# A change to a kernel

A Trainium2 kernel in raw Bass. Each change is traced through the code before it is run; then its result is given, and at the end why.

## The inputs

From the reference program:

~~~python
D_MODEL = 2048
BATCH = 1
SEQ = 256
DEPTH = 1
MIX_WIDTH = D_MODEL
RWKV_WIDTH = MIX_WIDTH // 2
RWKV_HEAD = 64
RWKV_HEADS = RWKV_WIDTH // RWKV_HEAD
DECAY_LORA = 64
AAA_LORA = 64
GATE_LORA = 160
RWKV_LN_EPS = 64e-5
ATT_WIDTH = MIX_WIDTH - RWKV_WIDTH
ATT_HEAD = 128
ATT_HEADS = ATT_WIDTH // ATT_HEAD
ATT_KV_HEADS = 2
IDX_HEADS = 16
IDX_HEAD = 64
TOPK_MAX = 256
Q_BLOCK = 128
ROPE_THETA = 500000.0
N_MEM = 256
CROSS_HEADS = 4
CROSS_HEAD = 128
D_FF = 4 * D_MODEL
NORM_EPS = 1e-5
RWKV_SPLITS = (RWKV_WIDTH, RWKV_WIDTH, RWKV_WIDTH, DECAY_LORA, AAA_LORA, GATE_LORA)
ATT_SPLITS = (ATT_WIDTH, ATT_KV_HEADS * ATT_HEAD, ATT_KV_HEADS * ATT_HEAD,
              IDX_HEADS * IDX_HEAD, IDX_HEAD, IDX_HEADS)
RWKV_COLS = sum(RWKV_SPLITS)
ATT_COLS = sum(ATT_SPLITS)
IN_COLS = RWKV_COLS + ATT_COLS
CHUNK = 64
N_META = 16
HEAD_DIM = 128
SB_HEADS = 8
FOX_HEADS = 8
SB_WIDTH = SB_HEADS * HEAD_DIM
FOX_WIDTH = FOX_HEADS * HEAD_DIM
MIX_WIDTH_2 = SB_WIDTH + FOX_WIDTH
def setup_inputs(seed=0):
    out = dict(first_inputs(seed))
    for name, value in second_inputs(seed + 1).items():
        if name != "x":
            out[name + "_2"] = value
    return out
def setup_inputs(seed=0):
    import zlib
    import numpy as np
    out = dict(_drawn_inputs(seed))
    spreads = {}
    factors = {'lnx_w': 3.428,
     'lnx_b': 3.432,
     'norm_cross': 7.908,
     'norm_mem': 5.568,
     'fox_q_gain_2': 5.643,
     'fox_k_gain_2': 6.148,
     'sb_out_gain_2': 8.11,
     'fox_out_gain_2': 13.262,
     'norm_ffn_2': 7.985}
    for name, (base, spread) in spreads.items():
        noise = np.random.default_rng([zlib.crc32(name.encode()), seed]).standard_normal(out[name].shape)
        drawn = base * np.exp(spread * noise) if base else spread * noise
        out[name] = jnp.asarray(drawn.astype(out[name].dtype))
    for name, factor in factors.items():
        out[name] = (out[name] * factor).astype(out[name].dtype)
    return out
~~~

## The kernel

This version passes the check below. Parts that the changes do not touch are left out, as marked.

~~~python
import numpy as np
import concourse.bass as bass
from concourse import mybir
from concourse.alu_op_type import AluOpType as ALU
from contextlib import ExitStack
FP32 = mybir.dt.float32
I32 = mybir.dt.int32
U32 = mybir.dt.uint32
FP32R = mybir.dt.float32r
ACT = mybir.ActivationFunctionType
AX = mybir.AxisListType.X
P = 128
D = 2048
SEQ = 256
TILES = SEQ // P
META = 16
CTX = META + SEQ
SLABS = D // P
# ... lines 19 to 23 left out
A_W, A_HEAD, A_HEADS, A_KV = 1024, 128, 8, 2
I_HEADS, I_HEAD = 16, 64
# ... lines 26 to 29 left out
HEADS2, HEAD2 = 8, 128
W2 = HEADS2 * HEAD2
C_IN = 7 * W2 + HEADS2
E_HEADS, E_TOP, N_KEYS = 8, 16, 128
# ... lines 34 to 43 left out
CHUNK = 512
SLOTS = 4
SLOT_SLABS = 2
PARTS = 4
AHEAD = 3
NEG = -1.0e30
TAKEN = -3.0e38
E_HALF = 0.6065306597126334
TWO_PI_HI = 6.28125
# ... lines 53 to 66 stand in the diff
    def slab(self, i, c, n):
        return i * (self.per_body * self.slabs) + (self.slab0 + c * self.slabs + n)
    def tile(self, i, c, j):
        t = c * self.tiles + j
        return t % SLOTS, i * self.turns + (self.turn0 + t // SLOTS + 1)
def lay_out(products):
    turn, slab, used = 0, 0, [0] * 8
    for g in products:
        g.turn0, g.slab0, g.used0 = turn, slab, list(used)
# ... lines 76 to 78 left out
class Chain:
    def __init__(self, eng, sem):
        self.eng, self.sem, self.n = eng, sem, 0
# ... lines 82 to 86 left out
def build(nc, A, out):
    with ExitStack() as ctx:
# ... lines 89 to 95 left out
        XN, RING = SLABS * CTX, SLOTS * SLOT_SLABS * CHUNK
# ... lines 97 to 101 left out
        for name, off, n in (("w_hi", RING, PARTS * CHUNK), ("w_lo", RING + PARTS * CHUNK, PARTS * CHUNK),
# ... lines 103 to 107 left out
            if n:
                parts[off] = ctx.enter_context(nc.sbuf_tensor(name, [P, n], FP32R))
# ... lines 110 to 139 left out
        ident = take(P)
# ... lines 141 to 149 left out
        gains = take(7, SLABS)
        small = take(552)
        assert top[0] == X0
        xT = (part_at(X0, SLABS, CTX), part_at(X0 + XN, SLABS, CTX))
# ... lines 154 to 156 left out
        bank = lambda k: acc[:, k, :]
        ssum, var, rstd = small[:, 0:4], small[:, 4:8], small[:, 8:12]
# ... lines 159 to 240 left out
        pinv = small[:, 381:389].rearrange("p (b j) -> p b j", j=2)
        z = base
        sqT = at(z, HEADS2, SEQ); z += HEADS2 * SEQ
        skT = at(z, HEADS2, CTX); z += HEADS2 * CTX
        sv = at(z, TILES, W2); z += TILES * W2
        sv_meta = at(z, W2); z += W2
# ... lines 247 to 250 left out
        fgate = at(z, TILES, W2); z += TILES * W2
        vT = at(z, HEADS2, CTX); z += HEADS2 * CTX
        merged = at(z, TILES, D); z += TILES * D
        xn2 = merged
        ones = at(z, P); z += P
        prob2 = at(z, 3, CTX); z += 3 * CTX
        probT2 = at(z, 2, 3 * P); z += 6 * P
# ... lines 258 to 265 left out
        sq_k, sq_q = flat(merged)[:, 0:HEADS2 * CTX], flat(fgate)
        FOX_PIECES = [(flat(fkT)[:, a:min(a + CHUNK, HEADS2 * CTX)], sq_k[:, a:min(a + CHUNK, HEADS2 * CTX)], 1)
                      for a in range(0, HEADS2 * CTX, CHUNK)]
        FOX_PIECES += [(flat(fqT)[:, a:a + CHUNK], sq_q[:, a:a + CHUNK], 0) for a in range(0, D, CHUNK)]
        K_PIECES = len(FOX_PIECES) - D // CHUNK
        spare = stick.rearrange("p a b c -> p (a b c)")
# ... lines 272 to 277 stand in the diff
        gain_row = at(z, D); z += D
        pqT = at(z, 2 * E_HEADS, SEQ); z += 2 * E_HEADS * SEQ
        subk = at(z, 2 * E_HEADS, P); z += 2 * E_HEADS * P
        subkT = at(z, 2 * E_HEADS, P); z += 2 * E_HEADS * P
# ... lines 282 to 300 left out
        junk = scores[:, 0]
        diag = at(diag_at, 2, 4, P)
        EXPERT_PHASES = [(t, table) for t in range(TILES) for table in ("peer_u_2", "peer_v_2")]
        G = {}
        w = lambda n: A[n][0]
        for g in (
# ... lines 307 to 311 left out
            Product("mix", w("w_mix_out"), D, 0, [CHUNK] * 4, True, 2),
            Product("cross_q", w("w_q_cross"), D, 0, [CHUNK], False, 1),
            Product("cross_o", w("w_o_cross"), C_W, 0, [CHUNK] * 4, True, 4),
            Product("up0", w("w_up"), D, 0, [CHUNK] * (FF // CHUNK // 2), False, 2),
            Product("down0", w("w_down"), FF // 2, 0, [CHUNK] * 4, True, 2, 0, SEQ),
            Product("up1", w("w_up"), D, FF // 2, [CHUNK] * (FF // CHUNK // 2), False, 2),
            Product("down1", w("w_down"), FF // 2, 0, [CHUNK] * 4, True, 4, 0, SEQ, FF // 2),
# ... lines 319 to 327 stand in the diff
        ):
            G[g.name] = g
        lay_out(list(G.values()))
        following = dict(zip(list(G)[:-1], list(G)[1:]))
# ... lines 332 to 334 left out
        acc_free = [sem(f"acc_free{i}") for i in range(8)]
        def chunk_done(eng, g, c, i=0):
            eng.wait_ge(slab_used, g.slab(i, c, g.slabs - 1) + PARTS + 1)
        n_groups = {"x": 8, "mem": 8, "mixed": 8, "cross": 8, "o": 2, "mlp": 8, "meta": 4, "mix2": 8, "fox": 4, "sb": 4, "ffn": 8}
        g0, n0 = {}, 0
# ... lines 340 to 354 left out
        s_tr, s_xh, s_xT = sem("transposed"), sem("x_hi_ready"), sem("xT_ready")
# ... lines 356 to 396 left out
        s_tanh, s_sig, s_lt, s_lT = sem("tanh_done"), sem("gate_sigmoid"), sem("lora_turned"), sem("loraT_ready")
        s_zd, s_ad, s_gd, s_cd = sem("z_done"), sem("a_done"), sem("g_done"), sem("c_done")
# ... lines 399 to 403 left out
            "y_rooted", "lnx_loaded", "y_var", "y_sd", "y_rwkv", "out_written"))
        a_S, a_sm, a_pr, a_T, a_PT, a_O, a_done = (sem(n) for n in (
            "scores_done", "max_ready", "prob_ready", "prob_turned", "probT_ready", "output_done", "output_read"))
# ... lines 407 to 417 stand in the diff
        s_meta, s_c2, s_vt, s_vr, s_lg, s_lf0, s_lf1, s_lf2, s_ct, s_cc = (sem(n) for n in (
            "meta_loaded", "const2_ready", "values_turned", "values_read", "logits_done", "logits_biased", "logits_log",
            "cum_ready", "cum_turned", "cum_column"))
        s_fs, s_fp, s_fr, s_fn, s_l, s_fg, s_mg, s_erow = (sem(n) for n in (
# ... lines 422 to 431 left out
        def _(sp):
            def stream(g):
                rows = g.w.rearrange("(s p) n -> p s n", p=P)
                def body(i):
                    for c in range(g.per_body):
                        width = g.widths[c]
                        for j in range(g.tiles):
# ... lines 439 to 441 left out
                            cols = bass.ds(i * (g.per_body * CHUNK) + g.col0 + c * CHUNK, width)
# ... lines 443 to 465 left out
        def _(pool):
# ... lines 467 to 474 left out
            def rests(*names):
                for name in names:
                    g = G[name]
                    def body(i):
                        for c in range(g.per_body):
                            width = g.widths[c]
                            for s in range(g.slabs):
                                slot, k = g.tile(i, c, s // SLOT_SLABS)[0], s % PARTS
                                pool.wait_ge(hi_ready, g.slab(i, c, s) + 1)
                                pool.tensor_tensor(w_lo[:, k, 0:width], ring[:, slot, s % SLOT_SLABS, 0:width],
                                                   w_hi[:, k, 0:width].bitcast(FP32), ALU.subtract).then_inc(lo_ready, 1)
                    loop(pool, g.bodies, body)
# ... lines 487 to 568 left out
            rests("mix", "cross_q", "cross_o", "up0", "down0", "up1", "down1")
            for k in range(8):
                pool.wait_ge(acc_free[k], G["fox_kv"].used0[k] + 1)
            pool.dma_start(w_logit, A["w_in_2"][0].rearrange("(s p) n -> p s n", p=P)[:, :, 7 * W2:C_IN]).then_inc(s_meta, 16)
# ... lines 573 to 579 stand in the diff
            for phase, (t, table) in enumerate(EXPERT_PHASES):
                for j in range(P):
                    n, r = j // 4 % 4, phase * 8 + j // 16
                    if j % 32 == 0:
# ... lines 584 to 591 left out
        def _(act):
            step = Chain(act, s_act)
            def norm_start(name, src, rows=P, xn=xn):
                act.activation(xn[0:rows, 0], src(0), ACT.Square, accum_out=ssum[0:rows, 0:1]).then_inc(s_ss, 1)
            def norm_finish(name, src, rows=P, xn=xn):
                tiles = norm_tiles[name]
                act.wait_ge(s_var, norm_no[name] + 1)
                act.activation(rstd[0:rows, 0:tiles], var[0:rows, 0:tiles], ACT.Sqrt).then_inc(s_sd, 1)
                act.wait_ge(s_rstd, norm_no[name] + 1)
                if name != "final":
                    act.activation(xn[0:rows, 0], src(0), ACT.Copy, scale=var[0:rows, 0:1]).then_inc(s_xn, 1)
# ... lines 603 to 605 left out
            def hi(g, i, c, s, width=None):
                width = width or g.widths[min(c, len(g.widths) - 1)]
                slot, turn = g.tile(i, c, s // SLOT_SLABS)
                if s % SLOT_SLABS == 0:
                    act.wait_ge(tile_full[slot], 16 * turn)
                act.wait_ge(slab_used, g.slab(i, c, s) + 1)
                act.activation(w_hi[:, s % PARTS, 0:width], ring[:, slot, s % SLOT_SLABS, 0:width], ACT.Copy).then_inc(hi_ready, 1)
            def round_and_read(g, read=lambda i, c: None, before_last=None, between={}):
                def chunk(i, c, last):
                    for s in range(AHEAD, g.slabs):
                        hi(g, i, c, s)
                        if (c, s) in between:
                            between[c, s]()
                    for s in range(AHEAD):
                        if not last:
                            hi(g, i, c + 1, s)
                        elif g.name in following:
                            hi(G[following[g.name]], 0, 0, s)
                        if (c + 1, s) in between:
                            between[c + 1, s]()
                    read(i, c)
                def body(i):
                    for c in range(g.per_body):
                        chunk(i, c, False)
                if g.bodies > 1:
                    loop(act, g.bodies - 1, body)
                if before_last:
                    before_last()
                for c in range(g.per_body):
                    chunk(g.bodies - 1, c, c == g.per_body - 1)
            def round_turned(name, dst, gain, rows=P, tiles=TILES, slabs=SLABS, off=META, some=None, slab0=0, quarter=None):
                for t in some or range(tiles):
                    for k in range(slabs // 4) if quarter is None else (quarter,):
                        group = g0[name] + t * (slabs // 4) + k
                        act.wait_ge(s_tr, group + 1)
                        src = bank(4 + group % 4)[:, 0:4 * rows].rearrange("p (s c) -> p s c", s=4)
                        cols = slice(off + t * P, off + t * P + rows)
                        if gain is None:
                            act.activation(dst[:, 4 * k:4 * k + 4, cols], src, ACT.Copy).then_inc(s_xh, 1)
                            continue
                        for j in range(4):
                            last = act.activation(dst[:, 4 * k + j, cols], src[:, j], ACT.Copy,
                                                  scale=gains[:, gain, slab0 + 4 * k + j:slab0 + 4 * k + j + 1])
                        last.then_inc(s_xh, 1)
            def reader(g, put):
                def read(i, c):
                    chunk_done(act, g, c, i)
                    for t in range(TILES):
                        k = 2 * (c % 2) + t
                        put(t, i, c, bank(k)[:, 0:g.widths[c]]).then_inc(acc_free[k], 1)
                return read
# ... lines 657 to 810 left out
            def read_cq(i, c):
                chunk_done(act, G["cross_q"], 0)
                for f in range(4):
                    act.activation(cqT[:, f], bank(f)[:, 0:SEQ], ACT.Copy, scale=C_HEAD ** -0.5).then_inc(acc_free[f], 1)
# ... lines 815 to 819 left out
            for k in range(8):
                act.wait_ge(acc_free[k], G["up0"].used0[k] + 1)
            norm_rows("mlp", lambda t: h[:, t])
            act.dma_start(final_gain, A["norm_final"].partition_broadcast(P)).then_inc(s_fgain, 16)
            act.dma_start(hmeta[0:META], A["meta_tokens_2"]).then_inc(s_hm, 16)
# ... lines 825 to 833 left out
            for k in range(8):
                act.wait_ge(acc_free[k], G["fox_kv"].used0[k] + 1)
# ... lines 836 to 838 left out
            round_turned("mix2", xT[0], 4)
            def reader_T(name, dsts, width, scale=1.0):
                g = G[name]
                def read(i, c):
# ... lines 843 to 849 stand in the diff
            def reader_packed(name, dst, scale=1.0):
                g = G[name]
                def read(i, c):
                    chunk_done(act, g, c, i)
                    for k in range(2):
                        b = 2 * (c % 2) + k
                        act.activation(flat(dst)[:, (2 * c + k) * CHUNK:(2 * c + k + 1) * CHUNK], bank(b),
                                       ACT.Copy, scale=scale).then_inc(acc_free[b], 1)
                return read
            def read_values(v, v_meta, n, n0, b):
                rows = P if n < TILES else META
# ... lines 861 to 866 stand in the diff
                act.wait_ge(s_lf0, 1)
                step(act.activation(logf[0:HEADS2, 1], logf[0:HEADS2, 0], ACT.Abs))
                act.preload_act_table_set("natural_log_exp_and_others")
                step(act.activation(logf[0:HEADS2, 1], logf[0:HEADS2, 1], ACT.Exp, scale=-1.0))
                act.activation(logf[0:HEADS2, 1], logf[0:HEADS2, 1], ACT.Ln, bias=1.0).then_inc(s_lf1, 1)
            def fox_roots(i):
                n = FOX_PIECES[i][0].shape[-1]
                act.wait_ge(s_fp, i + 1)
                if i >= 4:
                    act.wait_ge(s_fn, i - 3)
                act.activation(fox_root[:, i % 4, 0:n], bank(piece_bank(i))[:, 0:n], ACT.Sqrt,
                               scale=1.0 / HEAD2, bias=eps_col).then_inc(s_fr, 1)
# ... lines 879 to 886 left out
            def stick_log(m):
                act.wait_ge(a_S, m + 1)
                act.wait_ge(a_sm, m - 2)
# ... lines 890 to 893 left out
            def two_exps(m):
                act.wait_ge(a_sm, m + 1)
                act.wait_ge(a_done, m - 3)
                act.wait_ge(a_T, m - 2)
                pr = prob2[:, m % 3, 0:two_nk(m)]
                if m < M_SB:
                    act.activation(pr, pr, ACT.Exp, bias=nmax[:, m % 3, 0:1], accum_out=psums[:, m % 4, 0:1]).then_inc(a_pr, 1)
                else:
                    act.activation(pr, stick[:, m % 3, 1, 0:two_nk(m)], ACT.Exp).then_inc(a_pr, 1)
            def two_blocks(m):
# ... lines 904 to 911 stand in the diff
                if 0 <= k - 1 < 16:
                    two_exps(m0 + k - 1)
                if 0 <= k - 2 < 16:
# ... lines 915 to 954 stand in the diff
                    act.activation(subkT[:, 4 * k:4 * k + 4], bank(4 + k).rearrange("p (j c) -> p j c", j=4), ACT.Copy).then_inc(s_skT, 1)
            round_and_read(G["out2_sb"], between={(2, 5): read_subkeys})
            for k in range(8):
                act.wait_ge(acc_free[k], G["query"].used0[k] + 1)
            norm_rows("ffn", lambda t: h[:, t], P, xn3)
            round_turned("ffn", xT[0], 6)
            def read_scores(c):
                act.wait_ge(s_sp, c + 1)
                b = 4 * (c % 2)
                act.activation(scores[:, :, c * CHUNK:(c + 1) * CHUNK], acc[:, b:b + TILES], ACT.Copy).then_inc(s_sc, 1)
            round_and_read(G["query"], reader_T("query", (pqT, pqT[:, 8:16]), SEQ),
                           between={(c + 1, 12): lambda c=c: read_scores(c) for c in range(3)})
# ... lines 967 to 986 left out
        def _(dve):
            step = Chain(dve, s_vec)
            TT, TS, STT, RED = dve.tensor_tensor, dve.tensor_scalar, dve.scalar_tensor_tensor, dve.tensor_reduce
# ... lines 990 to 1002 left out
            def rest_turned(name, dst, gain, rows=P, tiles=TILES, slabs=SLABS, off=META, slab0=0):
                for t in range(tiles):
                    for k in range(slabs // 4):
                        group = g0[name] + t * (slabs // 4) + k
                        dve.wait_ge(s_xh, group + 1)
                        src = bank(4 + group % 4)[:, 0:4 * rows].rearrange("p (s c) -> p s c", s=4)
                        cols = slice(off + t * P, off + t * P + rows)
                        hi, lo = (x[:, 4 * k:4 * k + 4, cols] for x in dst)
                        if gain is None:
                            last = TT(lo, src, hi.bitcast(FP32), ALU.subtract)
                        else:
                            for j in range(4):
                                last = STT(lo[:, j], src[:, j], gains[:, gain, slab0 + 4 * k + j:slab0 + 4 * k + j + 1],
                                           hi[:, j].bitcast(FP32), ALU.mult, ALU.subtract)
                        last.then_inc(s_xT, 1)
# ... lines 1018 to 1274 left out
            dve.tensor_copy(cumf, bank(4)[:, 0:TILES * HEADS2].rearrange("p (t h) -> p t h", t=TILES)).then_inc(s_cc, 1)
            for c in range(2):
                for k in (2 * c, 2 * c + 1):
                    dve.wait_ge(acc_free[k], G["fox_q"].used0[k] + 2)
                cols = slice(c * 4 * SEQ, (c + 1) * 4 * SEQ)
                TT(sq_q[:, cols], flat(fqT)[:, cols], flat(fqT)[:, cols], ALU.mult).then_inc(s_fs, 1)
            for i in range(K_PIECES, len(FOX_PIECES)):
                fox_norm(i)
            def two_prepare(m):
                sb, t, hd = two_of(m)
# ... lines 1285 to 1288 left out
                if not sb:
                    pr = prob2[:, m % 3, 0:nk]
                    step(STT(pr, z, cumf[:, t, hd:hd + 1], causal[:, t, 0:nk], ALU.add, ALU.add))
                    RED(nmax[:, m % 3, 0:1], pr, AX, ALU.max, negate=True).then_inc(a_sm, 1)
                    return
                a, b, c = (stick[:, m % 3, k, 0:nk] for k in range(3))
                dve.wait_ge(s_l, m - M_SB + 1)
                step(STT(b, z, 0.0, a, ALU.max, ALU.add))
                step(dve.tensor_tensor_scan(c[:, ::-1], b[:, ::-1], seen[:, t, 0:nk][:, ::-1], 0.0, ALU.add, ALU.mult))
                step(TT(b, z, c, ALU.subtract))
                TT(b, b, strict[:, t, 0:nk], ALU.add).then_inc(a_sm, 1)
            def two_finish(m):
                sb, t, hd = two_of(m)
                first = (0 if sb else W2) + hd * P
                dst = merged[:, t, first:first + P]
# ... lines 1304 to 1323 stand in the diff
                    k = 2 * (c % 2) + t
# ... lines 1325 to 1342 stand in the diff
            dve.wait_ge(s_erow, 32)
            dve.wait_ge(s_xn, xn0["ffn"] + 1)
            dve.wait_ge(s_xd, xd0["ffn"] + 1)
            for t in range(TILES):
# ... lines 1347 to 1350 left out
            hi, lo = picked[:, 1].bitcast(U32), picked[:, 2].bitcast(U32)
# ... lines 1352 to 1364 left out
            def choose(t, c):
                hs, ks, js = slice(2 * c, 2 * c + 2), slice(4 * c, 4 * c + 4), slice(2 * c * E_TOP, 2 * (c + 1) * E_TOP)
                shape = [P, 2, E_TOP, E_TOP]
# ... lines 1368 to 1383 left out
                for q_ in range(2):
                    at_ = picked[:, 1 + q_, js].rearrange("p (h k) -> p h k", h=2).unsqueeze(3).to_broadcast(shape)
# ... lines 1386 to 1435 left out
            for t in range(TILES):
                dve.wait_ge(rows_used[3], (2 * t + 1) * 8 + 9)
                for c in range(4):
                    cols = h[:, t, c * CHUNK:(c + 1) * CHUNK]
                    TT(cols, bank(4 * t + c), cols, ALU.add).then_inc(s_hb, 1)
        @block.tensor
        def _(pe):
            for k in range(8):
                pe.sem_inc(acc_free[k], 1)
            pe.sem_inc(slab_used, PARTS)
            def product(g, x, before={}):
                def body(i):
# ... lines 1448 to 1458 stand in the diff
                                before[c, s]()
                            pe.wait_ge(lo_ready, g.slab(i, c, s) + 1)
                            k = s % PARTS
                            for n, (wp, xp) in enumerate(((w_hi, x[0]), (w_hi, x[1]), (w_lo, x[0]))):
                                kw = dict(start=s == 0 and n == 0, stop=s == g.slabs - 1 and n == 2)
                                if g.tok:
# ... lines 1465 to 1479 left out
            def turn(name, is_norm, block_of, rows=P, tiles=TILES, slabs=SLABS, some=None):
                for t in some or range(tiles):
                    group = g0[name] + t * (slabs // 4)
                    if is_norm:
                        if t == 0:
                            pe.wait_ge(s_xn, xn0[name] + 1)
                        else:
                            pe.wait_ge(s_xd, xd0[name] + 1)
                    for k in range(slabs // 4):
                        if group >= 4:
                            pe.wait_ge(s_xT, group - 3)
                        for j in range(4):
                            last = pe.transpose(bank(4 + group % 4)[:, j * rows:(j + 1) * rows],
                                                block_of(t, 4 * k + j), ident[0:rows, 0:rows])
                        last.then_inc(s_tr, 1)
                        group += 1
# ... lines 1496 to 1521 left out
            for t in range(TILES):
                tok = slice(t * P, (t + 1) * P)
# ... lines 1524 to 1774 left out
            def turn_values(n, b):
                for hd in range(HEADS2):
                    src = vT[:, hd, META + n * P:META + (n + 1) * P] if n < TILES else vT[:, hd, 0:META]
                    last = pe.transpose(bank(b + hd // 4)[0:src.shape[-1], (hd % 4) * P:(hd % 4 + 1) * P], src, ident)
                last.then_inc(s_vt, 1)
# ... lines 1780 to 1788 left out
            def fox_sums(i):
                x, sq, is_k = FOX_PIECES[i]
                pe.wait_ge(s_fs, (1, 1, 2, 2, 2, 3, 3, 4, 4)[i])
                if i == 1:
                    pe.wait_ge(s_vr, 3)
                if i == 3:
                    pe.wait_ge(s_lf0, 1)
                if i == 5:
                    pe.wait_ge(s_cc, 1)
                if i >= 4:
                    pe.wait_ge(s_fr, i - 3)
                pe.matmul(bank(piece_bank(i))[:, 0:sq.shape[-1]], ones, sq, start=True, stop=True).then_inc(s_fp, 1)
            def fox_values(n):
                if n == 0:
                    for k in range(4, 8):
                        pe.wait_ge(acc_free[k], G["fox_q"].used0[k] + 1)
                if n == 2:
                    pe.wait_ge(s_vr, 1)
# ... lines 1807 to 1815 left out
            product(G["fox_q"], xT, {(0, 3): lambda: fox_values(0), (0, 4): lambda: fox_values(1), (0, 7): lambda: fox_values(2),
                                     (0, 9): logits, (0, 14): lambda: fox_sums(0), (0, 15): lambda: fox_sums(1),
                                     (1, 2): lambda: fox_sums(2), (1, 4): lambda: fox_sums(3), (1, 7): lambda: fox_sums(4),
                                     (1, 12): turn_cum})
            product(G["sb_k"], xT, {(0, 5): lambda: fox_sums(5), (0, 7): lambda: fox_sums(6), (0, 9): lambda: fox_sums(7),
                                    (0, 11): lambda: fox_sums(8), (1, 0): lambda: pe.wait_ge(s_fr, len(FOX_PIECES))})
# ... lines 1822 to 1828 stand in the diff
                pe.matmul(two_z(m), fqT[:, hd, tok], fkT[:, hd, 0:nk], start=True, stop=False)
                pe.matmul(two_z(m), pick[0:HEADS2, hd], logf[0:HEADS2, 1, 0:nk], start=False, stop=True).then_inc(a_S, 1)
# ... lines 1831 to 1888 stand in the diff
                for k in range(4):
                    for j in range(4):
                        last = pe.transpose(bank(4 + k)[:, j * P:(j + 1) * P], subk[:, 4 * k + j], ident)
                    last.then_inc(s_sk, 1)
            product(G["out2_sb"], xT, {(2, 1): turn_subkeys})
            pe.wait_ge(s_skT, 4)
            turn("ffn", True, lambda t, s: xn3[:, t, s * P:(s + 1) * P])
            pe.wait_ge(s_xT, g0["ffn"] + 8)
            g = G["query"]
            def key_scores(c):
                for k in range(4 * (c % 2), 4 * (c % 2) + 4):
                    pe.wait_ge(acc_free[k], g.used0[k] + c // 2 + 2)
# ... lines 1901 to 1905 left out
            before = {(c + 1, 8): lambda c=c: key_scores(c) for c in range(3)}
            for c in (2, 3):
                before[c, 0] = lambda c=c: pe.wait_ge(s_sc, c - 1)
            product(g, xT, before)
            key_scores(3)
            for k in range(8):
                pe.wait_ge(acc_free[k], G["query"].used0[k] + G["query"].uses(k) + 1)
# ... lines 1913 to 1937 left out
~~~

## The check

Each version is built for the chip and then run in the instruction-level simulator with its race detector on. The run must end, and the outputs must be finite and agree with the reference within bounds. A version can fail by a data race, a semaphore race, a deadlock, NaN or inf, wrong values, a read of memory that it has not written, or a refusal by the build. The simulator fills memory that was never written with NaN and refuses most reads of bytes that still belong to an earlier tile.

## Change 1, to the kernel above

~~~diff
--- before.py
+++ after.py
@@ -53,14 +53,16 @@
 TWO_PI_LO = 0.0019353071795864769
 PI = 3.1415925
 class Product:
-    def __init__(self, name, w, k, col0, widths, tok, per_body, lo=META, hi=CTX, row0=0, packed=False):
+    def __init__(self, name, w, k, col0, widths, tok, per_body, lo=META, hi=CTX, row0=0, packed=False, near=False):
         self.name, self.w, self.k, self.col0, self.widths, self.tok = name, w, k, col0, widths, tok
         self.row0, self.slabs = row0, k // P
         self.per_body, self.bodies = per_body, len(widths) // per_body
-        self.lo, self.hi, self.packed = lo, hi, packed
+        self.lo, self.hi, self.packed, self.near = lo, hi, packed, near
         self.tiles = k // (P * SLOT_SLABS)
         self.turns = self.tiles * per_body // SLOTS
     def uses(self, bank):
+        if self.near:
+            return self.per_body * (bank < 4)
         if not (self.tok or self.packed):
             return sum(bank // 4 == c % 2 for c in range(self.per_body))
         return sum(bank // 2 == c % 2 for c in range(self.per_body))
@@ -272,6 +274,7 @@
         fox_root = spare[:, 0:4 * CHUNK].rearrange("p (k c) -> p k c", k=4)
         piece_bank = lambda i: (7, 4, 5, 6)[i % 4]
         fox_turned = parts[BASE + FF * SEQ // 2 // P]
+        fox_bank = lambda c, t: bank(3 if (c, t) == (1, 1) else 7)
         foxT = tuple(fox_turned[:, n * 8 * SEQ:(n + 1) * 8 * SEQ].rearrange("p (s c) -> p s c", s=8) for n in range(2))
         z = base
         hb = at(z, TILES, D); z += TILES * D
@@ -319,9 +322,9 @@
             Product("fox_kv", w("w_in_2"), D, 4 * W2, [CHUNK] * 4, False, 4, 0),
             Product("fox_q", w("w_in_2"), D, 3 * W2, [CHUNK] * 2, False, 2, packed=True),
             Product("sb_k", w("w_in_2"), D, W2, [CHUNK] * 2, False, 2, 0),
+            Product("sb_q", w("w_in_2"), D, 0, [CHUNK] * 2, False, 2, packed=True),
+            Product("sb_v", w("w_in_2"), D, 2 * W2, [CHUNK] * 2, False, 2, 0, near=True),
             Product("fox_gate", w("w_in_2"), D, 6 * W2, [CHUNK] * 2, True, 2),
-            Product("sb_q", w("w_in_2"), D, 0, [CHUNK] * 2, False, 2, packed=True),
-            Product("sb_v", w("w_in_2"), D, 2 * W2, [CHUNK] * 2, False, 2, 0),
             Product("out2_fox", w("w_out_2"), W2, 0, [CHUNK] * 4, True, 4, 0, SEQ, W2),
             Product("out2_sb", w("w_out_2"), W2, 0, [CHUNK] * 4, True, 4),
             Product("query", w("peer_w_query_2"), D, 0, [CHUNK] * 4, False, 4),
@@ -407,11 +410,22 @@
         M_DSA, M_CROSS, M_FOX, M_SB = 0, 8, 12, 28
         two_of = lambda m: (m >= M_SB, (m - M_FOX) % 16 // HEADS2, (m - M_FOX) % HEADS2)
         two_nk = lambda m: META + (two_of(m)[1] + 1) * P
-        two_z = lambda m: bank(4 + m % 2)[:, 0:two_nk(m)]
-        two_turned, two_out = bank(6), bank(7)[:, 0:P]
-        fox_at = lambda k: 2 * k
-        sb_at = lambda k: 4 + 3 * k // 2
-        FOX_SLOTS, SB_SLOTS = {fox_at(k): k for k in range(19)}, {sb_at(k): k for k in range(19)}
+        two_bank = lambda m: bank(4 + m % 3)
+        two_z = lambda m: two_bank(m)[:, 0:two_nk(m)]
+        two_out = lambda m: two_bank(m)[:, 3 * P:4 * P]
+        def places(first, second, n, ahead):
+            a, b = G[first], G[second]
+            if n < 2 * a.slabs + ahead:
+                return first, divmod(n, a.slabs)
+            return second, divmod(n - 2 * a.slabs, b.slabs)
+        def hooks(first, second, calls, ahead=0):
+            found = {first: {}, second: {}}
+            for n, f in sorted(calls, key=lambda e: e[0]):
+                name, key = places(first, second, n, ahead)
+                before = found[name].get(key)
+                found[name][key] = f if before is None else (lambda f=f, before=before: (before(), f()))
+            return found[first], found[second]
+        step_at = lambda k: 3 * k + 1
         s_ang, s_trig, s_rope, s_kturn, s_kT2 = (sem(n) for n in ("angle_ready", "sines_ready", "rotated", "keys_turned", "keyT_ready"))
         s_qturn, s_qT2, s_ix, s_rel, s_acc2, s_sel = (sem(n) for n in (
             "queries_turned", "queryT_ready", "index_product", "relu_ready", "index_added", "selected"))
@@ -573,7 +587,7 @@
             step(pool.memset(pick[0:HEADS2], 0.0))
             keep(pick[0:HEADS2], [[-1, HEADS2], [0, P]], 0, 1, ALU.not_equal, 1.0)
             pool.memset(ones, 1.0).then_inc(s_c2, 1)
-            rests("fox_kv", "fox_q", "sb_k", "fox_gate", "sb_q", "sb_v", "out2_fox", "out2_sb", "query")
+            rests("fox_kv", "fox_q", "sb_k", "sb_q", "sb_v", "fox_gate", "out2_fox", "out2_sb", "query")
             for k in range(4):
                 pool.sem_inc(rows_used[k], 1)
             pool.wait_ge(s_sp, 4)
@@ -843,7 +857,7 @@
                     chunk_done(act, g, c, i)
                     flat = dsts[c // 2].rearrange("p h c -> p (h c)")
                     for f in range(4):
-                        at_, b = i * (8 * width) + (c % 2 * 4 + f) * width, 4 * (c % 2) + f
+                        at_, b = i * (8 * width) + (c % 2 * 4 + f) * width, f if g.near else 4 * (c % 2) + f
                         act.activation(flat[:, bass.ds(at_, width)], bank(b)[:, 0:width],
                                        ACT.Copy, scale=scale).then_inc(acc_free[b], 1)
                 return read
@@ -861,6 +875,11 @@
                 dst = v[:, n] if n < TILES else v_meta[0:META]
                 act.wait_ge(s_vt, n0 + n + 1)
                 act.activation(dst, acc[0:rows, b:b + 2].rearrange("p a c -> p (a c)"), ACT.Copy).then_inc(s_vr, 1)
+            def read_half_values(e):
+                n, half = e // 2, e % 2
+                rows, cols = (P if n < TILES else META), slice(half * CHUNK, (half + 1) * CHUNK)
+                act.wait_ge(s_vt, 4 + e)
+                act.activation(sv[:, n, cols] if n < TILES else sv_meta[0:META, cols], bank(7)[0:rows], ACT.Copy).then_inc(s_vr, 1)
             def log_gates():
                 act.wait_ge(s_lg, 1)
                 act.activation(logf[0:HEADS2, 0], bank(6)[0:HEADS2, 0:CTX], ACT.Identity, bias=fbias[0:HEADS2]).then_inc(s_lf0, 1)
@@ -904,8 +923,8 @@
                 n = two_nk(m) - META
                 act.wait_ge(a_T, m + 1)
                 act.wait_ge(a_O, m - 1)
-                act.activation(probT2[0:META, m % 2, 0:P], two_turned[0:META, 0:P], ACT.Copy)
-                act.activation(probT2[:, m % 2, P:P + n], two_turned[:, P:P + n], ACT.Copy).then_inc(a_PT, 1)
+                act.activation(probT2[0:META, m % 2, 0:P], two_bank(m)[0:META, 0:P], ACT.Copy)
+                act.activation(probT2[:, m % 2, P:P + n], two_bank(m)[:, P:P + n], ACT.Copy).then_inc(a_PT, 1)
             def two_slot(m0, k):
                 if m0 == M_SB and k < 16:
                     stick_log(m0 + k)
@@ -915,40 +934,45 @@
                     two_blocks(m0 + k - 2)
             def square_heads(t, kind):
                 act.wait_ge(a_done, (M_FOX if kind else M_SB) + (t + 1) * HEADS2)
-                act.activation(spare[:, t * W2:(t + 1) * W2], merged[:, t, kind * W2:(kind + 1) * W2], ACT.Square,
+                junk = spare[:, t * W2:(t + 1) * W2] if kind else fgate[:, t]
+                act.activation(junk, merged[:, t, kind * W2:(kind + 1) * W2], ACT.Square,
                                accum_out=ssum[:, t:t + 1]).then_inc(s_ss, 1)
             def root_heads(name):
                 act.wait_ge(s_var, norm_no[name] + 1)
                 act.activation(rstd[:, 0:2], var[:, 0:2], ACT.Sqrt).then_inc(s_sd, 1)
-            def gate_sigmoid(t):
-                act.activation(fgate[:, t], fgate[:, t], ACT.Sigmoid).then_inc(s_fg, 1)
+            def round_fox(c, t):
+                group = g0["fox"] + 2 * c + t
+                act.wait_ge(s_tr, group + 1)
+                src = fox_bank(c, t).rearrange("p (s c) -> p s c", s=4)
+                for j in range(4):
+                    last = act.activation(foxT[0][:, 4 * c + j, t * P:(t + 1) * P], src[:, j], ACT.Copy,
+                                          scale=gains[:, 5, 8 + 4 * c + j:8 + 4 * c + j + 1])
+                last.then_inc(s_xh, 1)
+            calls = [(step_at(k) + 4, lambda k=k: two_slot(M_FOX, k)) for k in range(18)]
+            calls += [(59, lambda: square_heads(0, 1)), (60, lambda: square_heads(1, 1)), (62, lambda: root_heads("fox"))]
+            in_q, in_v = hooks("sb_q", "sb_v", calls, AHEAD)
+            round_and_read(G["sb_q"], reader_packed("sb_q", sqT, HEAD2 ** -0.5), between=in_q)
+            round_and_read(G["sb_v"], reader_T("sb_v", (vT,), CTX), between=in_v)
             g = G["fox_gate"]
-            round_and_read(g, reader(g, lambda t, i, c, src: act.activation(
-                fgate[:, t, c * CHUNK:(c + 1) * CHUNK], src, ACT.Copy)),
-                between={((at_ + 4) // 16, (at_ + 4) % 16): lambda k=k: two_slot(M_FOX, k) for at_, k in FOX_SLOTS.items() if at_ < 32})
-            round_and_read(G["sb_q"], reader_packed("sb_q", sqT, HEAD2 ** -0.5), between={
-                (0, 4): lambda: two_slot(M_FOX, 16), (0, 6): lambda: two_slot(M_FOX, 17),
-                (0, 8): lambda: gate_sigmoid(0), (0, 9): lambda: gate_sigmoid(1),
-                (0, 10): lambda: square_heads(0, 1), (0, 11): lambda: square_heads(1, 1), (0, 13): lambda: root_heads("fox"),
-                (1, 5): lambda: round_turned("fox", foxT[0], 5, slabs=8, off=0, some=(0,), slab0=8, quarter=0),
-                (1, 6): lambda: round_turned("fox", foxT[0], 5, slabs=8, off=0, some=(0,), slab0=8, quarter=1),
-                (1, 8): lambda: round_turned("fox", foxT[0], 5, slabs=8, off=0, some=(1,), slab0=8, quarter=0),
-                (1, 9): lambda: round_turned("fox", foxT[0], 5, slabs=8, off=0, some=(1,), slab0=8, quarter=1)})
-            round_and_read(G["sb_v"], reader_T("sb_v", (vT,), CTX))
-            def sb_values(n):
-                if n == 0:
-                    act.preload_act_table_set("natural_log_exp_and_others")
-                read_values(sv, sv_meta, n, 3, 6)
-            sb_hooks = {((at_ + 4) // 8, (at_ + 4) % 8): lambda k=k: two_slot(M_SB, k) for at_, k in SB_SLOTS.items() if at_ < 30}
-            sb_hooks.update({(0, 5): lambda: sb_values(0), (0, 6): lambda: sb_values(1), (0, 7): lambda: sb_values(2)})
-            round_and_read(G["out2_fox"], between=sb_hooks)
-            for t in range(TILES):
-                square_heads(t, 0)
-            root_heads("sb")
-            chunk_done(act, G["out2_fox"], 3)
+            def read_gate(i, c):
+                chunk_done(act, g, c)
+                for t in range(TILES):
+                    k = 2 * c + t
+                    act.activation(fgate[:, t, c * CHUNK:(c + 1) * CHUNK], bank(k), ACT.Sigmoid).then_inc(acc_free[k], 1)
+                act.preload_act_table_set("natural_log_exp_and_others")
+            calls = [(38, lambda: round_fox(1, 1))] + [(step_at(k) + 4, lambda k=k: two_slot(M_SB, k)) for k in range(18)]
+            calls += [(4 + e, lambda e=e: read_half_values(e)) for e in range(6)]
+            calls += [(23, lambda: round_fox(0, 0)), (25, lambda: round_fox(0, 1)), (37, lambda: round_fox(1, 0))]
+            calls += [(50, lambda: square_heads(0, 0)), (60, lambda: square_heads(1, 0)), (61, lambda: root_heads("sb"))]
+            for e, at_ in enumerate((64, 65, 66)):
+                calls.append((at_, lambda e=e: round_turned("sb", xT[0], 5, slabs=8, some=(e // 2,), quarter=e % 2)))
+            in_gate, in_out = hooks("fox_gate", "out2_fox", calls, AHEAD)
+            act.preload_act_table_set("natural_log_exp_and_others")
+            round_and_read(g, read_gate, between=in_gate)
+            round_and_read(G["out2_fox"], between=in_out)
+            round_turned("sb", xT[0], 5, slabs=8, some=(1,), quarter=1)
             act.dma_start(gain_row, A["norm_ffn_2"][0].partition_broadcast(P)).then_inc(s_erow, 16)
             act.dma_start(subk, A["peer_sub_keys_2"][0].rearrange("h q n c -> n (h q) c")).then_inc(s_erow, 16)
-            round_turned("sb", xT[0], 5, slabs=8)
             def read_subkeys():
                 for k in range(4):
                     act.wait_ge(s_sk, k + 1)
@@ -1304,20 +1328,32 @@
                 dve.wait_ge(a_O, m + 1)
                 if not sb:
                     step(dve.reciprocal(pinv[:, m % 4, 0:1], psums[:, m % 4, 0:1]))
-                    TS(dst, two_out, pinv[:, m % 4, 0:1], None, ALU.mult).then_inc(a_done, 1)
+                    TS(dst, two_out(m), pinv[:, m % 4, 0:1], None, ALU.mult).then_inc(a_done, 1)
                 else:
-                    dve.tensor_copy(dst, two_out).then_inc(a_done, 1)
+                    dve.tensor_copy(dst, two_out(m)).then_inc(a_done, 1)
             for k in range(19):
+                if k >= 3:
+                    two_finish(M_FOX + k - 3)
                 if k < 16:
                     two_prepare(M_FOX + k)
-                if k >= 3:
-                    two_finish(M_FOX + k - 3)
             norm_scale("fox", 1e-6, P, W2)
             dve.wait_ge(s_rstd, norm_no["fox"] + 1)
-            for t in range(TILES):
-                dve.wait_ge(s_fg, t + 1)
-                STT(merged[:, t, W2:D], merged[:, t, W2:D], var[:, t:t + 1], fgate[:, t], ALU.mult, ALU.mult).then_inc(s_mg, 1)
-            rest_turned("fox", foxT, 5, slabs=8, off=0, slab0=8)
+            def gate_heads(c):
+                cols = slice(c * CHUNK, (c + 1) * CHUNK)
+                for t in range(TILES):
+                    k = 2 * c + t
+                    dve.wait_ge(acc_free[k], G["fox_gate"].used0[k] + 2)
+                    heads_ = merged[:, t, W2 + c * CHUNK:W2 + (c + 1) * CHUNK]
+                    STT(heads_, heads_, var[:, t:t + 1], fgate[:, t, cols], ALU.mult, ALU.mult).then_inc(s_mg, 1)
+            def rest_fox(c):
+                for t in range(TILES):
+                    dve.wait_ge(s_xh, g0["fox"] + 2 * c + t + 1)
+                    src = fox_bank(c, t).rearrange("p (s c) -> p s c", s=4)
+                    hi, lo = (x[:, 4 * c:4 * c + 4, t * P:(t + 1) * P] for x in foxT)
+                    for j in range(4):
+                        last = STT(lo[:, j], src[:, j], gains[:, 5, 8 + 4 * c + j:8 + 4 * c + j + 1],
+                                   hi[:, j].bitcast(FP32), ALU.mult, ALU.subtract)
+                    last.then_inc(s_xT, 1)
             def add_chunk(g, c):
                 chunk_done(dve, g, c)
                 for t in range(TILES):
@@ -1325,18 +1361,22 @@
                     cols = h[:, t, c * CHUNK:(c + 1) * CHUNK]
                     TT(cols, bank(k), cols, ALU.add).then_inc(acc_free[k], 1)
             for k in range(19):
+                if k >= 3:
+                    two_finish(M_SB + k - 3)
                 if k < 16:
                     two_prepare(M_SB + k)
-                if k >= 3:
-                    two_finish(M_SB + k - 3)
-                if k in (4, 9, 14):
-                    add_chunk(G["out2_fox"], (4, 9, 14).index(k))
+                if k in (5, 10):
+                    gate_heads((5, 10).index(k))
+                if k in (6, 10):
+                    rest_fox((6, 10).index(k))
+                if k in (13, 16, 18):
+                    add_chunk(G["out2_fox"], (13, 16, 18).index(k))
             norm_scale("sb", 1e-6, P, W2)
             dve.wait_ge(s_rstd, norm_no["sb"] + 1)
             for t in range(TILES):
                 TS(merged[:, t, 0:W2], merged[:, t, 0:W2], var[:, t:t + 1], None, ALU.mult).then_inc(s_mg, 1)
+            rest_turned("sb", xT, 5, slabs=8)
             add_chunk(G["out2_fox"], 3)
-            rest_turned("sb", xT, 5, slabs=8)
             add_to_h(G["out2_sb"])
             norm_scale("ffn", 1e-6, src=rows_of_h, xn=xn3)
             rest_turned("ffn", xT, 6)
@@ -1448,11 +1488,11 @@
                     for c in range(g.per_body):
                         width = g.widths[c]
                         two = g.tok or g.packed
-                        banks = range(2 * (c % 2), 2 * (c % 2) + 2) if two else range(4 * (c % 2), 4 * (c % 2) + 4)
+                        banks = range(2 * (c % 2), 2 * (c % 2) + 2) if two else range(4) if g.near else range(4 * (c % 2), 4 * (c % 2) + 4)
                         if (c, 0) in before:
                             before[c, 0]()
                         for b in banks:
-                            n = sum(1 for d in range(c) if d % 2 == c % 2)
+                            n = c if g.near else sum(1 for d in range(c) if d % 2 == c % 2)
                             pe.wait_ge(acc_free[b], i * g.uses(b) + g.used0[b] + n + 1)
                         for s in range(g.slabs):
                             if s and (c, s) in before:
@@ -1822,7 +1862,7 @@
             def two_scores(m):
                 sb, t, hd = two_of(m)
                 nk, tok = two_nk(m), slice(t * P, (t + 1) * P)
-                pe.wait_ge(a_sm, m - 1)
+                pe.wait_ge(a_done, m - 2)
                 if sb:
                     pe.matmul(two_z(m), sqT[:, hd, tok], skT[:, hd, 0:nk], start=True, stop=True).then_inc(a_S, 1)
                     return
@@ -1831,58 +1871,78 @@
             two_parts = lambda m: [(0, META)] + [(META + b * P, P) for b in range(two_of(m)[1] + 1)]
             def two_turn(m):
                 pe.wait_ge(a_pr, m + 1)
-                pe.wait_ge(a_PT, m)
+                pe.wait_ge(a_sm, m + 1)
                 for n, (off, size) in enumerate(two_parts(m)):
-                    last = pe.transpose(two_turned[0:size, n * P:(n + 1) * P], prob2[:, m % 3, off:off + size], ident)
+                    last = pe.transpose(two_bank(m)[0:size, n * P:(n + 1) * P], prob2[:, m % 3, off:off + size], ident)
                 last.then_inc(a_T, 1)
             def two_values(m):
                 sb, t, hd = two_of(m)
                 cols = slice(hd * P, (hd + 1) * P)
                 pe.wait_ge(a_PT, m + 1)
-                pe.wait_ge(a_done, m)
                 for n, (off, size) in enumerate(two_parts(m)):
                     v = (sv_meta if sb else fv_meta)[0:META, cols] if n == 0 else (sv if sb else fv)[:, n - 1, cols]
-                    last = pe.matmul(two_out, probT2[0:size, m % 2, n * P:(n + 1) * P], v, start=n == 0, stop=n == t + 1)
+                    last = pe.matmul(two_out(m), probT2[0:size, m % 2, n * P:(n + 1) * P], v, start=n == 0, stop=n == t + 1)
                 last.then_inc(a_O, 1)
-            def two_slot(m0, k):
-                if k < 16:
-                    two_scores(m0 + k)
+            def two_late(m0, k):
+                if 0 <= k - 2 < 16:
+                    two_turn(m0 + k - 2)
                 if 0 <= k - 3:
                     two_values(m0 + k - 3)
-                if 0 <= k - 2 < 16:
-                    two_turn(m0 + k - 2)
-            def fox_slot(k):
-                if k == 0:
-                    for b in range(4, 8):
-                        pe.wait_ge(acc_free[b], G["fox_gate"].used0[b] + 1)
-                    pe.wait_ge(s_fn, len(FOX_PIECES))
-                    pe.wait_ge(s_cc, 1)
-                two_slot(M_FOX, k)
-            product(G["fox_gate"], xT, {(at_ // 16, at_ % 16): lambda k=k: fox_slot(k) for at_, k in FOX_SLOTS.items() if at_ < 32})
-            def turn_fox(t):
-                pe.wait_ge(s_mg, t + 1)
-                turn("fox", False, lambda t, s: merged[:, t, W2 + s * P:W2 + (s + 1) * P], slabs=8, some=(t,))
-            product(G["sb_q"], xT, {(0, 0): lambda: fox_slot(16), (0, 2): lambda: fox_slot(17), (0, 4): lambda: fox_slot(18),
-                                    (1, 1): lambda: turn_fox(0), (1, 4): lambda: turn_fox(1)})
-            product(G["sb_v"], xT, {(1, 0): lambda: pe.wait_ge(s_xT, g0["fox"] + 4)})
-            pe.wait_ge(s_xT, g0["fox"] + 4)
-            def sb_values(n):
-                if n == 0:
-                    for b in range(4, 8):
-                        pe.wait_ge(acc_free[b], G["out2_fox"].used0[b] + 1)
+            def fox_first():
+                for b in range(4, 8):
+                    pe.wait_ge(acc_free[b], G["sb_q"].used0[b] + 1)
+                pe.wait_ge(s_fn, len(FOX_PIECES))
+                pe.wait_ge(s_cc, 1)
+            calls = [(step_at(0), fox_first)] + [(step_at(k) + 1, lambda k=k: two_scores(M_FOX + k)) for k in range(16)]
+            calls += [(step_at(k), lambda k=k: two_late(M_FOX, k)) for k in range(2, 19)]
+            in_q, in_v = hooks("sb_q", "sb_v", calls)
+            product(G["sb_q"], xT, in_q)
+            product(G["sb_v"], xT, in_v)
+            def turn_half_values(e):
+                n, half = e // 2, e % 2
+                if e == 0:
+                    for b in range(4):
+                        pe.wait_ge(acc_free[b], G["sb_v"].used0[b] + 3)
                 else:
-                    pe.wait_ge(s_vr, 3 + n)
-                turn_values(n, 6)
-            def sb_slot(k):
-                if k == 2:
-                    pe.wait_ge(s_vr, 6)
-                two_slot(M_SB, k)
-            sb_hooks = {(at_ // 8, at_ % 8): lambda k=k: sb_slot(k) for at_, k in SB_SLOTS.items() if at_ < 32}
-            sb_hooks.update({(0, n + 1): lambda n=n: sb_values(n) for n in range(3)})
-            product(G["out2_fox"], foxT, sb_hooks)
-            pe.wait_ge(a_done, M_SB + 16)
-            pe.wait_ge(s_mg, 2 * TILES)
-            turn("sb", False, lambda t, s: merged[:, t, s * P:(s + 1) * P], slabs=8)
+                    pe.wait_ge(s_vr, 3 + e)
+                for j in range(4):
+                    hd = 4 * half + j
+                    src = vT[:, hd, META + n * P:META + (n + 1) * P] if n < TILES else vT[:, hd, 0:META]
+                    last = pe.transpose(bank(7)[0:src.shape[-1], j * P:(j + 1) * P], src, ident)
+                last.then_inc(s_vt, 1)
+            def turn_fox(c, t):
+                group = 2 * c + t
+                pe.wait_ge(s_mg, group + 1)
+                pe.wait_ge(s_xT, g0["fox"] + (0, 1, 2, 2)[group])
+                if group == 0:
+                    pe.wait_ge(s_vr, 9)
+                if group == 3:
+                    pe.wait_ge(acc_free[3], G["out2_fox"].used0[3] + 1)
+                for j in range(4):
+                    first = W2 + (4 * c + j) * P
+                    last = pe.transpose(fox_bank(c, t)[:, j * P:(j + 1) * P], merged[:, t, first:first + P], ident)
+                last.then_inc(s_tr, 1)
+            def values_ready():
+                pe.wait_ge(s_vr, 9)
+            def turn_sb(t, k):
+                group = g0["sb"] + 2 * t + k
+                pe.wait_ge(a_done, M_SB + 16)
+                pe.wait_ge(s_mg, 2 * TILES + t + 1)
+                pe.wait_ge(s_xT, group - 3)
+                for j in range(4):
+                    last = pe.transpose(bank(4 + group % 4)[:, j * P:(j + 1) * P], merged[:, t, (4 * k + j) * P:(4 * k + j + 1) * P], ident)
+                last.then_inc(s_tr, 1)
+            calls = [(35, lambda: turn_fox(1, 1))] + [(step_at(k) + 1, lambda k=k: two_scores(M_SB + k)) for k in range(16)]
+            calls += [(1 + e, lambda e=e: turn_half_values(e)) for e in range(6)] + [(step_at(3), values_ready)]
+            calls += [(step_at(k), lambda k=k: two_late(M_SB, k)) for k in range(2, 19)]
+            calls += [(20, lambda: turn_fox(0, 0)), (22, lambda: turn_fox(0, 1)), (34, lambda: turn_fox(1, 0)),
+                      (36, lambda: pe.wait_ge(s_xT, g0["fox"] + 4))]
+            calls += [(61 + e, lambda e=e: turn_sb(e // 2, e % 2)) for e in range(3)]
+            in_gate, in_out = hooks("fox_gate", "out2_fox", calls)
+            product(G["fox_gate"], xT, in_gate)
+            pe.wait_ge(s_xT, g0["fox"] + 2)
+            product(G["out2_fox"], foxT, in_out)
+            turn_sb(1, 1)
             pe.wait_ge(s_xT, g0["sb"] + 4)
             def turn_subkeys():
                 pe.wait_ge(s_erow, 32)
~~~

### Trace

1. Hunks in order.
 - `Product` gains `near`; `uses` returns `per_body` for banks 0-3.
 - `fox_bank`: bank 7, or bank 3 for (1,1).
 - Product order becomes sb_k, sb_q, sb_v(near), fox_gate, out2_fox.
 - `two_bank(m)` = 4 + m%3 holds scores, transposes and output (columns 384-511). `hooks`/`places` are added, and `step_at(k)=3k+1`.
 - Pool's `rests` order changes, and `reader_T` uses bank f when near.
 - ACT gets `read_half_values`, `two_blocks` on `two_bank`, `square_heads` junk in `fgate[:, t]` for sb, `round_fox`, and `read_gate` with Sigmoid.
 - DVE runs finish before prepare, and gets `gate_heads`, `rest_fox`, and new add_chunk places.
 - PE gets near banks, a `two_scores` wait on `a_done`, `two_turn`, `two_late`, `turn_half_values`, `turn_fox` and `turn_sb`.

2. Product order. Pool's list is fox_kv, fox_q, sb_k, sb_q, sb_v, fox_gate, out2_fox, which matches the table. PE and ACT issue the products in that order too. The streaming loop on SP is left out; `following` derives from G.

3. Near counts. sb_v has per_body 2 and bodies 1. Chunk 0 waits `used0[b]+1`, chunk 1 waits `used0[b]+2` on banks 0-3, and `reader_T` increments bank f once per chunk. `uses` gives 2 for banks 0-3 and 0 for 4-7. sb_q is packed: chunk 0 uses banks 0,1 and chunk 1 uses 2,3, so it gives banks 4-7 nothing. Does PE chunk 1 deadlock against ACT's read of chunk 0? ACT rounds slabs 3..15 of chunk 0 and 0..2 of chunk 1, then reads chunk 0. PE needs no later slab before that read. Closed.

4. `places`. fox_gate has 16 slabs and 2 chunks, so n=0..31 is chunk 0/1. On PE (ahead 0), n=32 goes to out2_fox with `divmod(0,8)`=(0,0). On ACT (ahead 3), n=32..34 stay in the first product as (2,0..2). In `chunk`, for c=1 last, `(c+1,s)`=(2,s) with s<3 is called. For the second product n=35 is (0,3) and is reached by range(AHEAD, 8). n=66 in out2_fox is 34, so (4,2), reached by c+1=4, s=2. PE's 63 is 31, so (3,7), which is legal. For sb_q/sb_v ACT's largest n is 62, which is 30: (1,14). PE's `step_at(18)`=55. All keys are reachable.

5. Fox pipeline on PE. At 3k+1: `two_late` turns k-2 and runs values k-3; at 3k+2: scores k. Scores m wait `a_done >= m-2`, meaning m-3 finished, and m-3 is the earlier holder of the bank. At k, values k-3 was issued at 3k+1, so DVE can finish k-3 before prepare k, which the swapped loop does. The first m=12 waits a_done >= 10; earlier increments cover the 12 before it, as a_done counts m. M_SB=28 waits 26, so m=25 done, whose bank is 4+25%3=5; 28%3=1 is bank 5. Consistent.

6. Within one bank: scores occupy columns 0..nk, up to 272. The transposes write columns 0..384 over them. `two_turn` waits a_pr >= m+1 and now a_sm >= m+1. For fox, prepare's STT reads z, then RED raises a_sm in DVE order after `step`. For sb, the last read of z is `TT(b, z, c)` under step, before a_sm; ACT's `stick_log` reads z before s_l, which DVE waited on. Closed. The output at columns 384-511 does not overlap the turned columns. Its `start=True` clears the bank's written bits only, and the Trainium skill's PSUM page says the data stays. ACT read the turned data by a_PT, which `two_values` waits for. Could PE write values while ACT or DVE reads the same bank? a_PT m covers the only reader of m's bank at that time. Transposes of m likewise follow a_sm and a_pr.

7. Does dropping `pe.wait_ge(a_PT, m)` or the a_done wait in values lose protection? Banks are per m, and reuse comes three later behind a_done. probT2[m%2] on ACT waits a_O >= m-1. prob2[m%3] is written by DVE at prepare m, when slot m-3 has been transposed: finish m-3 waited a_O m-2, which follows turn m-3 on PE. For sb, `two_exps` waits a_T >= m-2. Closed.

8. ACT order at fox slots: `two_slot(k)` sits at 3k+5, doing exps k-1 and blocks k-2. PE's turn of k-2 at 3k+1 needs exps k-2, which ACT issues in slot k-1 at 3k+2. PE at slab 3k+1 therefore needs ACT past slab 3k+2. ACT's rounding of slab n needs `slab_used >= slab+1` with a PARTS offset of 4, so rounding of slab n needs PE done with slab n-4. For ACT to reach n=3k+2 PE must have finished slab 3k-2. PE is at the hook of 3k+1, having finished 3k. Good. Values k-3 need blocks k-3, ACT slot k-1 at 3k+2, which needs a_T for k-3 from PE at 3k-2. Fine. ACT slot k at 3k+5 needs PE finished 3k+1 and turn k-2 issued at 3k+1. Fine.

9. Heads of sb. ACT `square_heads(0,0)` at 50 waits a_done >= 36, so m=35 finished, k=7+3=10 in DVE. DVE at k=10 runs finish, prepare 10, gate_heads(1), rest_fox(1). rest_fox(1) comes after m=35's finish, so square needs only the finish. It overwrites `fgate[:,0]` as junk. gate_heads(1) reads `fgate[:, t, 512:1024]` in DVE at k=10, after that finish. Is ACT's write to fgate[:,0] ordered after DVE's read? ACT earlier at 37 and 38 runs round_fox(1,0) and round_fox(1,1), which wait s_tr from turn_fox(1,*), which wait s_mg >= 3 and 4, raised by gate_heads(1). So both reads precede. Closed.

10. Fox turns. PE turn_fox(0,0) at 20 waits s_mg 1, so gate_heads(0) at DVE k=5, after prepare 5. Prepare 5 needs scores 5 at PE 17, and its log from `stick_log` at ACT 20, which is reachable as PE has finished 19. gate_heads(0) waits acc_free of banks 0,1: read_gate(0), ACT after chunk 0 including slabs 16..18. ACT at n=19 comes after read_gate(0), and read_gate needs PE finished chunk 0 (slab 15). PE hook 20 has finished 19. Good. DVE finish for k=5 needs values 2 at PE 16. Good.
 turn_fox(0,1) at 22 waits s_xT fox+1: rest_fox(0) in DVE at k=6, first t=0, needs s_xh from round_fox(0,0) at ACT 23. ACT 23 needs PE finished 19. But DVE at k=6 first runs finish 3 (values 3 at PE 19) and prepare 6, with scores 6 at PE 20 and stick_log(6) at ACT 23. Is the hook order at 20 scores or turn_fox first? step_at(6)+1=20: the sort is stable, and scores come first in `calls`. Turn_fox(0,0) then waits s_mg 1 from k=5: fine. At ACT 23: two_slot(6) is first, exps 5 needing a_sm 5 from prepare 5, then blocks 4 needing turn 4 at PE 19. Good. DVE rest_fox(0) t=1 needs turn_fox(0,1) at PE 22 and round_fox(0,1) at ACT 25, needing PE finished 21. PE 22 proceeds; then PE 23 scores 7, and slab 25 needs ACT at 25. Good.

11. Second half. turn_fox(1,0) at PE 34 waits s_mg 3 from DVE k=10: finish 7 (values at PE 31), prepare 10 (scores at PE 32, stick_log(10) at ACT 35; ACT 35 needs PE finished 31). gate_heads(1) waits read_gate(1), banks 2 and 3, ACT after (2,2) = n 34. ACT's (2,2) must not wait on a later PE step: slot 9 at 32 needs turn 7 at 28. Then ACT 35 and slot 10: exps 9, blocks 8 with turn 8 at PE 31. Good.
 At PE 35, turn_fox(1,1) is listed first, before `two_scores(11)` and others. It waits s_mg 4, `s_xT >= fox+2` and acc_free[3] at out2_fox's first value, satisfied by read_gate(1). It writes bank 3. Slab 35 is out2_fox chunk 0 on banks 0,1, so bank 3 is free. s_mg 4 comes in DVE k=10 right after s_mg 3. Good.
 DVE rest_fox(1) t=0 needs round_fox(1,0) at ACT 37, needing PE finished 33; ACT 38 round_fox(1,1). ACT 38 also has slot 11 after it in list order. PE 36 waits s_xT fox+4: needs ACT 38, which needs PE finished 34. PE at hook 36 has finished 35. Good. out2_fox slab 4 is n=36, which is chunk 1 of foxT (blocks 4-7), exactly gated. Chunk 1 of the product (n=40) uses banks 2,3 after the turn was read: s_xT +4 precedes it.

12. Value halves. turn_half_values(e) at 1+e uses bank 7, waits s_vr 3+e; ACT waits s_vt 4+e with e=0 giving 4 after the fox's three. Final s_vr 9. PE e=0 waits banks 0-3 at `sb_v.used0+3`, covering both reads. ACT at n=4 needs PE finished 0. Hook 1 needs read of sb_v chunk 1, before fox_gate's slab 3 on ACT. Fine. sv_meta half goes to rows 0..15. Could sv overlap something live? Its region is unchanged in name. sqT is written earlier than before, during fox attention; `at` layout gives it its own bytes, though lines 247-250 are left out. vT was read by fox values before sb_v's reader, via s_vt 3.

13. sb tail. DVE add_chunk at k=13,16,18 for chunks 0,1,2. Chunk 2 reuses banks 0,1 and waits add_chunk(0), at PE n=48: DVE k=13 needs finish 10 (values at 40), prepare 13 (scores 41, ACT 44). Fine. Chunk 3 at n=56 waits add_chunk(1), k=16: finish 13 at PE 49. Fine. At 61 turn_sb needs a_done 44, and s_mg 5 after DVE's k=18. That includes add_chunk(2), whose `chunk_done` needs PE past slab 55. Finish 15 uses values at PE 55. norm_scale needs squares at ACT 60 and root at ACT 61, needing PE finished 57. Good. Groups land on 4+group%4: `turn_sb` waits s_xT group-3, and bank 7's earlier fox user is behind fox+4. xT[0] is overwritten from ACT 64 while fox_gate was its last reader, earlier on PE. rest_turned sb in DVE precedes add_chunk 3. ACT 64..66 need PE at 61-63: PE slab 63 needs ACT at 63. Good.

14. s_mg totals: 4 fox plus 2 sb; `turn_sb` uses 2*TILES+t+1 = 5,6. s_xT, s_tr and s_xh for fox count 4 each in issue order 0,1,2,3 on all three engines. `square_heads(0,1)` at 59 uses `spare`, aliasing stick; the fox phase does not hold stick there, and stick_log of sb comes later on ACT, behind the `s_var` wait of `root_heads("fox")`, which DVE raises after `s_ss`; DVE's writes to stick follow s_l. The riskiest accesses are score bank reuse, closed by `a_done` m-2, and fgate junk, closed through s_mg and s_tr. Semaphore counts only rise. The forecast is a pass, with residual doubt from left-out lines.

Verdict before the run: it passes the check (chance of passing: 73 in 100).

### Result

The version passed the check.

## Why change 1 passed

A near version deadlocked:

~~~text
DeadlockException: Deadlock detected!
simulate(): machine quiescent with 26 timeline(s) still parked — deadlock:
  core 0 I-11404: parked on SemWait { wait: SyncWait { sync_type: semaphore, id: 122, ant_name: Some("x_hi_ready"), wait_mode: sem_ge_imm, wait_value: Some(58), wait_reg: None }, receive_overhead_ns: 7 }
  core 0 I-1380: parked on SemWait { wait: SyncWait { sync_type: semaphore, id: 105, ant_name: Some("lo_ready"), wait_mode: sem_ge_imm, wait_value: Some(1064), wait_reg: None }, receive_overhead_ns: 0 }
[cut]
~~~

From that version to this one:

~~~diff
--- before.py
+++ after.py
@@ -961,7 +961,7 @@
                     act.activation(fgate[:, t, c * CHUNK:(c + 1) * CHUNK], bank(k), ACT.Sigmoid).then_inc(acc_free[k], 1)
                 act.preload_act_table_set("natural_log_exp_and_others")
-            calls = [(step_at(k) + 4, lambda k=k: two_slot(M_SB, k)) for k in range(18)]
+            calls = [(38, lambda: round_fox(1, 1))] + [(step_at(k) + 4, lambda k=k: two_slot(M_SB, k)) for k in range(18)]
             calls += [(4 + e, lambda e=e: read_half_values(e)) for e in range(6)]
-            calls += [(23, lambda: round_fox(0, 0)), (25, lambda: round_fox(0, 1)), (37, lambda: round_fox(1, 0)), (38, lambda: round_fox(1, 1))]
+            calls += [(23, lambda: round_fox(0, 0)), (25, lambda: round_fox(0, 1)), (37, lambda: round_fox(1, 0))]
             calls += [(50, lambda: square_heads(0, 0)), (60, lambda: square_heads(1, 0)), (61, lambda: root_heads("sb"))]
             for e, at_ in enumerate((64, 65, 66)):
@@ -1933,8 +1933,8 @@
                     last = pe.transpose(bank(4 + group % 4)[:, j * P:(j + 1) * P], merged[:, t, (4 * k + j) * P:(4 * k + j + 1) * P], ident)
                 last.then_inc(s_tr, 1)
-            calls = [(step_at(k) + 1, lambda k=k: two_scores(M_SB + k)) for k in range(16)]
+            calls = [(35, lambda: turn_fox(1, 1))] + [(step_at(k) + 1, lambda k=k: two_scores(M_SB + k)) for k in range(16)]
             calls += [(1 + e, lambda e=e: turn_half_values(e)) for e in range(6)] + [(step_at(3), values_ready)]
             calls += [(step_at(k), lambda k=k: two_late(M_SB, k)) for k in range(2, 19)]
-            calls += [(20, lambda: turn_fox(0, 0)), (22, lambda: turn_fox(0, 1)), (34, lambda: turn_fox(1, 0)), (35, lambda: turn_fox(1, 1)),
+            calls += [(20, lambda: turn_fox(0, 0)), (22, lambda: turn_fox(0, 1)), (34, lambda: turn_fox(1, 0)),
                       (36, lambda: pe.wait_ge(s_xT, g0["fox"] + 4))]
             calls += [(61 + e, lambda e=e: turn_sb(e // 2, e % 2)) for e in range(3)]
~~~

One place where the two versions differ is slab 35 on PE. `two_scores(M_SB + 11)` falls there (`step_at(11) + 1`), as does `turn_fox(1, 1)`. The scores wait `a_done >= m - 2`, which is 37, so head 36 must be finished. DVE does that as the first call of k = 11. But DVE must first leave k = 10, whose `rest_fox(1)` with t = 1 waits `s_xh` for `round_fox(1, 1)`, which waits for `turn_fox(1, 1)`.

`hooks` sorts stably, so list order decides. Putting `(35, lambda: turn_fox(1, 1))` first issues the turn before the blocking scores. ACT needs the same at 38: `two_slot(M_SB, 11)` begins with `stick_log`, which waits for those scores, so `round_fox(1, 1)` must come before it.

The near version had both late. Its message fits: the printed `n_groups` before fox sum to 54 (8+8+8+8+2+8+4+8), and 54 + 2 + 1 + 1 = 58, likely the parked `x_hi_ready` wait (the building of `g0` is left out). The `lo_ready` 1064 wait names no engine and cannot be recounted from the printed lines. The deciding rule comes from the code: engine program order plus these waits. Moving only one of the two calls: not run.

On a chip. No chip run of this version is shown, and a pass in the simulator leaves that open.

The trace in hindsight. Step 11 decided it: it saw that turn_fox(1,1) "is listed first, before `two_scores(11)`" and that ACT 38 "also has slot 11 after it in list order". It did not say what those orders prevent: scores 11 wait for finish 8 at DVE k = 11, behind `rest_fox(1)`. Step 14 therefore names bank reuse and the `fgate` junk as riskiest and omits this cycle. Step 12 left the `at` layout partly to left-out lines, and step 2 the SP streaming loop; the pass settles those doubts for the simulator.

To carry over. When calls merged onto one slab hook run in list order, check for each engine whether an earlier call waits, through another engine's program order, for something that a later call on the same hook must issue.
